# A change to a kernel

A Trainium2 kernel in Tile. Each change is traced through the code before it is run; then its result is given, and at the end why.

## The inputs

From the reference program:

~~~python
D_MODEL = 2048
BATCH = 1
SEQ = 256
DEPTH = 1
EPS = 1e-6
N_BRANCH = 3
BRANCH_WIDTH = D_MODEL // 4
SGU_GROUPS = 8
SGU_GROUP_DIM = BRANCH_WIDTH // SGU_GROUPS
SGU_CHUNK = 128
MOBA_HEADS = 8
MOBA_HEAD_DIM = BRANCH_WIDTH // MOBA_HEADS
MOBA_BLOCK = 256
MOBA_TOPK = 3
MOBA_QBLOCK = 64
POOL_WINDOWS = (2, 4, 8, 16)
POOL_GROUPS = 4
POOL_GROUP_DIM = BRANCH_WIDTH // POOL_GROUPS
IN_SPLIT_POINTS = tuple(BRANCH_WIDTH * i for i in range(1, 7))
IN_WIDTH = 6 * BRANCH_WIDTH + N_BRANCH * D_MODEL
D_FF = 11 * D_MODEL // 4
CONV_WIDTH = 3
N_MOD = 6
kernel_name = "hybrid_sgu_moba_pool_block"
_first_inputs = setup_inputs
_narrow_inputs = setup_inputs
~~~

The reference program's inputs, by name, type and shape:

~~~text
x: float32 [1, 256, 2048]
c: float32 [1, 2048]
g_pre_mix: float32 [1, 2048]
g_post_mix: float32 [1, 2048]
g_pre_ffn: float32 [1, 2048]
g_post_ffn: float32 [1, 2048]
w_ada: float32 [1, 2048, 12288]
b_ada: float32 [1, 12288]
w_in: float32 [1, 2048, 9216]
b_in: float32 [1, 9216]
sgu_norm_g: float32 [1, 512]
sgu_w: float32 [1, 8, 128, 128]
sgu_b: float32 [1, 8, 128]
pool_w: float32 [1, 4, 128, 128]
pool_scale: float32 [1, 512]
w_sgu_out: float32 [1, 512, 2048]
w_moba_out: float32 [1, 512, 2048]
w_pool_out: float32 [1, 512, 2048]
w_out: float32 [1, 2048, 2048]
w_up: float32 [1, 2048, 11264]
w_conv: float32 [1, 3, 11264]
b_conv: float32 [1, 11264]
w_down: float32 [1, 5632, 2048]
~~~

## The kernel

This version passes the check below.

~~~python
from collections import deque
from contextlib import ExitStack
import concourse.bass as bass
import concourse.tile as tile
from concourse import mybir
from concourse.masks import make_identity
from concourse._compat import with_exitstack
F32 = mybir.dt.float32
F32R = mybir.dt.float32r
AF = mybir.ActivationFunctionType
ALU = mybir.AluOpType
AX = mybir.AxisListType
P = 128
T = 256
D = 2048
KT = D // P
BW = 512
NH = 8
HD = 64
DFF = 11 * D // 4
NJ = DFF // BW
EPS = 1e-6
P4_BUFS = 24
RAW_BUFS = 4
HL_BUFS = 6
LOAD_AHEAD = 4
SPLIT_AHEAD = 2
SPLITS = (2, 2, 4, 4, 4)
GATES_PRE = (0, 1)
@with_exitstack
def kernel_body(
    ctx: ExitStack, tc: tile.TileContext,
    x, c, g_pre_mix, g_post_mix, g_pre_ffn, g_post_ffn, w_ada, b_ada, w_in, b_in,
    sgu_norm_g, sgu_w, sgu_b, pool_w, pool_scale, w_sgu_out, w_moba_out, w_pool_out,
    w_out, w_up, w_conv, b_conv, w_down, out,
):
    nc = tc.nc
    x, out = x[0], out[0]
    w_ada, w_in, w_out, w_up, w_down = w_ada[0], w_in[0], w_out[0], w_up[0], w_down[0]
    w_branch = (w_sgu_out[0], w_moba_out[0], w_pool_out[0])
    cp = ctx.enter_context(tc.tile_pool(name="cp", bufs=1))
    pp4 = ctx.enter_context(tc.tile_pool(name="p4", bufs=P4_BUFS))
    raws = ctx.enter_context(tc.tile_pool(name="raws", bufs=RAW_BUFS))
    hls = ctx.enter_context(tc.tile_pool(name="hls", bufs=HL_BUFS))
    accs = ctx.enter_context(tc.tile_pool(name="accs", bufs=4))
    ps_acc = ctx.enter_context(tc.tile_pool(name="ps_acc", bufs=3, space=bass.MemoryType.PSUM))
    ps_misc = ctx.enter_context(tc.tile_pool(name="ps_misc", bufs=2, space=bass.MemoryType.PSUM))
    def p4(name, shape=(4, 256), dt=F32):
        return pp4.tile([P, *shape], dt, name=name, tag="p4")
    def acc_ps(name):
        return ps_acc.tile([P, 4, 256], F32, name=name, tag="acc")
    def misc_ps(name):
        return ps_misc.tile([P, 512], F32, name=name, tag="misc")
    def row512(name):
        return accs.tile([P, 512], F32, name=name, tag="row")
    def bcast(src, off, n):
        return bass.AP(tensor=src.tensor, offset=src.offset + off, ap=[[0, P], [1, n]])
    def rows(src, off, n):
        return bass.AP(tensor=src.tensor, offset=src.offset + off, ap=[[P, n], [1, P]])
    crow = cp.tile([16, P], F32, name="crow")
    nc.sync.dma_start(crow, rows(c, 0, 16))
    xq = {}
    def load_x(q, eng):
        xq[q] = p4(f"x{q}", (2, 512))
        eng.dma_start(xq[q], x[:, q * 512:(q + 1) * 512].rearrange("(a p) n -> p a n", p=P))
    for q in range(4):
        load_x(q, nc.sync)
    t1 = cp.tile([108, P], F32, name="t1")
    t2 = cp.tile([96, P], F32, name="t2")
    nc.scalar.dma_start(t2, rows(b_ada, 0, 96))
    nc.scalar.dma_start(t1[0:16], rows(g_pre_mix, 0, 16))
    nc.scalar.dma_start(t1[16:32], rows(g_pre_ffn, 0, 16))
    nc.scalar.dma_start(t1[32:104], rows(b_in, 0, 72))
    nc.scalar.dma_start(t1[104:108], rows(pool_scale, 0, 4))
    ident = cp.tile([P, P], F32, name="ident")
    make_identity(nc, ident)
    ones = cp.tile([P, P], F32, name="ones")
    nc.vector.memset(ones, 1.0)
    inv32 = cp.tile([P, 1], F32, name="inv32")
    nc.vector.memset(inv32, 1.0 / 32.0)
    eps = cp.tile([P, 1], F32, name="eps")
    nc.vector.memset(eps, EPS)
    crow_s = cp.tile([16, P], F32, name="crow_s")
    nc.scalar.activation(crow_s, crow, AF.Silu)
    cond = cp.tile([P, 16], F32, name="cond")
    pt = misc_ps("pt_c")
    nc.tensor.transpose(pt[:, :16], crow_s, ident[:16, :16])
    nc.vector.tensor_copy(cond, pt[:, :16])
    condrep = cp.tile([P, 16, 32], F32, name="condrep")
    nc.vector.tensor_copy(condrep, cond[:, :, None].to_broadcast([P, 16, 32]))
    cols = cp.tile([P, 108], F32, name="cols")
    bada = cp.tile([P, 96], F32, name="bada")
    gpm, gpf, bin_c, psc = cols[:, 0:16], cols[:, 16:32], cols[:, 32:104], cols[:, 104:108]
    bq = cp.tile([P, 4], F32, name="bq")
    def load_cols():
        pt = misc_ps("pt_t1")
        nc.tensor.transpose(pt[:, :108], t1, ident[:108, :108])
        nc.vector.tensor_copy(cols, pt[:, :108])
        pt = misc_ps("pt_t2")
        nc.tensor.transpose(pt[:, :96], t2, ident[:96, :96])
        nc.vector.tensor_copy(bada, pt[:, :96])
        nc.vector.tensor_scalar(bq, bin_c[:, 8:12], 0.125, None, op0=ALU.mult)
    dist = cp.tile([P, 384], F32, name="dist")
    nc.gpsimd.iota(dist[:, 0:128], pattern=[[-1, 128]], base=0, channel_multiplier=1,
                   allow_small_or_imprecise_dtypes=True)
    nc.gpsimd.iota(dist[:, 128:384], pattern=[[-1, 256]], base=128, channel_multiplier=1,
                   allow_small_or_imprecise_dtypes=True)
    nc.gpsimd.affine_select(out=dist[:, 0:128], in_=dist[:, 0:128], pattern=[[-1, 128]],
                            compare_op=ALU.is_ge, fill=1.0e30, base=0, channel_multiplier=1)
    nc.gpsimd.affine_select(out=dist[:, 128:384], in_=dist[:, 128:384], pattern=[[-1, 256]],
                            compare_op=ALU.is_ge, fill=1.0e30, base=128, channel_multiplier=1)
    rcnt = cp.tile([P, 4, 16], F32, name="rcnt")
    nc.gpsimd.iota(rcnt, pattern=[[0, 4], [1, 16]], base=1, channel_multiplier=0,
                   allow_small_or_imprecise_dtypes=True)
    for gi in range(4):
        nc.vector.tensor_scalar(rcnt[:, gi], rcnt[:, gi], float(2 ** (gi + 1)), None, op0=ALU.min)
    nc.vector.reciprocal(rcnt, rcnt)
    s1 = cp.tile([P, 16], F32, name="s1")
    sh1 = cp.tile([P, 16], F32, name="sh1")
    s2 = cp.tile([P, 16], F32, name="s2")
    sh2 = cp.tile([P, 16], F32, name="sh2")
    late = {}
    def load_mix_params():
        late["bvb"] = bvb = cp.tile([P, 2, 512], F32, name="bvb")
        nc.gpsimd.dma_start(bvb[:, 0], bcast(b_in, 512, 512))
        nc.gpsimd.dma_start(bvb[:, 1], bcast(b_in, 2048, 512))
        late["sng"] = sng = cp.tile([P, 512], F32, name="sng")
        nc.gpsimd.dma_start(sng, bcast(sgu_norm_g, 0, 512))
        late["poolw"] = poolw = cp.tile([P, 4, 128], F32, name="poolw")
        nc.gpsimd.dma_start(poolw, pool_w[0].rearrange("g c d -> c g d"))
        late["bsb"] = bsb = cp.tile([P, 4, 128], F32, name="bsb")
        for half in range(2):
            nc.gpsimd.dma_start(
                bsb[half * 64:half * 64 + 64],
                bass.AP(tensor=sgu_b.tensor, offset=sgu_b.offset + half * 128,
                        ap=[[0, 64], [256, 4], [1, 128]]))
    cv = cp.tile([P, 4, 88], F32, name="cv")
    def load_conv_params():
        for i in range(4):
            t3 = row512(f"t3_{i}")
            src = rows(w_conv, i * 2 * DFF, 88) if i < 3 else rows(b_conv, 0, 88)
            nc.gpsimd.dma_start(t3[:88, :128], src)
            late["t3", i] = t3
    def conv_param_cols():
        pt = misc_ps("pt_t3")
        for i in range(4):
            nc.tensor.transpose(pt[:, i * 88:i * 88 + 88], late["t3", i][:88, :128], ident[:88, :88])
        nc.vector.tensor_copy(cv, pt[:, :352].rearrange("p (a b) -> p a b", a=4))
    def rstd_from_sums(ss, name, n=D):
        r = cp.tile([P, 2], F32, name=name)
        nc.vector.tensor_reduce(r, ss, axis=AX.X, op=ALU.add)
        nc.scalar.activation(r, r, AF.Sqrt, bias=eps, scale=1.0 / n)
        nc.vector.reciprocal(r, r)
        return r
    def sum_squares(src, ss, q):
        for tt in range(2):
            junk = row512("junk")
            nc.scalar.activation(junk, src[:, tt], AF.Square, accum_out=ss[:, tt, q:q + 1])
    def diag_of(r, name):
        d = cp.tile([P, 2, P], F32, name=name, tag="diag")
        for tt in range(2):
            nc.vector.tensor_scalar(d[:, tt], ident, r[:, tt:tt + 1], None, op0=ALU.mult)
        return d
    def scaled_transpose(xq, d, kk, name):
        pt = misc_ps(name)
        for a in range(2):
            for tt in range(2):
                nc.tensor.matmul(pt[:, a * 256 + tt * 128:a * 256 + tt * 128 + 128],
                                 xq[:, tt, (kk + a) * 128:(kk + a + 1) * 128], d[:, tt],
                                 start=True, stop=True)
        return pt
    def split_act(dst_h, dst_l, src):
        nc.scalar.activation(dst_h, src, AF.Copy)
        nc.vector.tensor_tensor(dst_l, src, dst_h.bitcast(F32), op=ALU.subtract)
    def mm_b(ps, w, act, first, last):
        n = len(w)
        for i, (wh, wl) in enumerate(w):
            xh, xl = act(i)
            for nb in range(4):
                s = slice(nb * 128, nb * 128 + 128)
                st = first and i == 0 and nb % 2 == 0
                sp = last and i == n - 1
                nc.tensor.matmul(ps[:, nb], wh[:, s], xh, start=st, stop=False, skip_group_check=True)
                nc.tensor.matmul(ps[:, nb], wh[:, s], xl, start=False, stop=False, skip_group_check=True)
                nc.tensor.matmul(ps[:, nb], wl[:, s], xh, start=False, stop=sp, skip_group_check=True)
    def mm_a(ps, w, act, first, last):
        n = len(w)
        psv = ps.rearrange("p (a b) t -> p a (b t)", a=2)
        for i, (wh, wl) in enumerate(w):
            xh, xl = act(i)
            for tt in range(2):
                s = slice(tt * 128, tt * 128 + 128)
                st = first and i == 0
                sp = last and i == n - 1
                nc.tensor.matmul(psv[:, tt], xh[:, s], wh, start=st, stop=False)
                nc.tensor.matmul(psv[:, tt], xh[:, s], wl, start=False, stop=False)
                nc.tensor.matmul(psv[:, tt], xl[:, s], wh, start=False, stop=sp)
    items = []
    side = deque()
    pending = []
    def w_item(src, k0, nk, c0, *uses):
        w = 512 * len(uses)
        items.append(dict(kind="w", src=src[k0 * P:(k0 + nk) * P, c0:c0 + w], nk=nk, w=w, use=uses))
    def load(it):
        raw = raws.tile([P, 2048], F32, name="raw", tag="raw")
        v = raw[:, :it["nk"] * it["w"]].rearrange("p (k n) -> p k n", n=it["w"])
        nc.sync.dma_start(v, it["src"].rearrange("(k p) n -> p k n", p=P))
        it["raw"] = v
    def prep(it):
        if it["kind"] == "w":
            it["hl"] = []
            for u in range(it["w"] // 512):
                cs = slice(u * 512, u * 512 + 512)
                hl = []
                for k in range(0, it["nk"], 2):
                    n = min(2, it["nk"] - k)
                    h = hls.tile([P, 2, 512], F32R, name="wh", tag="wh")
                    l = hls.tile([P, 2, 512], F32R, name="wl", tag="wl")
                    nc.scalar.activation(h[:, :n], it["raw"][:, k:k + n, cs], AF.Copy)
                    nc.vector.tensor_tensor(l[:, :n], it["raw"][:, k:k + n, cs], h[:, :n].bitcast(F32),
                                            op=ALU.subtract)
                    hl += [(h[:, a], l[:, a]) for a in range(n)]
                it["hl"].append(hl)
        elif it["kind"] == "adad":
            it["use"](it["raw"])
    def fin_col(src, scale, sec, kt0, n):
        ps = misc_ps("fin")
        for i in range(n):
            nc.tensor.matmul(ps[:, i:i + 1], src[:, i * 128:i * 128 + 128], scale,
                             start=True, stop=True)
        b = bada[:, sec * 16 + kt0:sec * 16 + kt0 + n]
        if sec in (1, 4):
            dst, g = (s1, gpm) if sec == 1 else (s2, gpf)
            d = dst[:, kt0:kt0 + n]
            nc.vector.tensor_tensor(d, ps[:, :n], b, op=ALU.add)
            nc.vector.scalar_tensor_tensor(d, d, 1.0, g[:, kt0:kt0 + n], op0=ALU.add, op1=ALU.mult)
        else:
            d = (sh1 if sec == 0 else sh2)[:, kt0:kt0 + n]
            nc.vector.tensor_tensor(d, ps[:, :n], b, op=ALU.add)
    def ada_pe(sec, kt0, n):
        w = n * P
        kc = 16
        while kc * w > 2048:
            kc //= 2
        st = {}
        res = []
        for k0 in range(0, 16, kc):
            def use(raw, k0=k0):
                if k0 == 0:
                    st["ps"] = misc_ps("gemv")
                for kk in range(kc):
                    k = k0 + kk
                    q = k % 4
                    nc.tensor.matmul(st["ps"][q * 32:q * 32 + 32, :w], condrep[:, k], raw[:, kk],
                                     start=k < 4, stop=k >= 12)
                if k0 + kc == 16:
                    r = row512("grow")
                    nc.scalar.activation(r[:, :w], st["ps"][:, :w], AF.Copy)
                    fin_col(r, inv32, sec, kt0, n)
            c0 = sec * D + kt0 * P
            res.append(dict(kind="adap", src=w_ada[k0 * P:(k0 + kc) * P, c0:c0 + w], nk=kc, w=w, use=use))
        return res
    gtg = {}
    def ada_dve(sec, cb):
        st = {}
        res = []
        row = sec in (2, 5)
        for k0 in range(0, 16, 4):
            def use(raw, k0=k0):
                if k0 == 0:
                    st["a"], st["b"] = row512("acca"), row512("accb")
                    if row:
                        nc.vector.memset(st["a"], 0.0)
                        off = sec * D + cb * 512
                        nc.gpsimd.dma_start(st["a"][0:1], bass.AP(
                            tensor=b_ada.tensor, offset=b_ada.offset + off, ap=[[0, 1], [1, 512]]))
                for kk in range(4):
                    k = k0 + kk
                    a = st["b" if k % 2 == 0 else "a"]
                    sc = cond[:, k:k + 1]
                    if k == 0 or (k == 1 and not row):
                        nc.vector.tensor_scalar(a, raw[:, kk], sc, None, op0=ALU.mult)
                    else:
                        nc.vector.scalar_tensor_tensor(a, raw[:, kk], sc, a, op0=ALU.mult, op1=ALU.add)
                if k0 == 12:
                    a = st["a"]
                    nc.vector.tensor_tensor(a, a, st["b"], op=ALU.add)
                    def fin():
                        if row:
                            ps = misc_ps("gtrow")
                            nc.tensor.matmul(ps, ones, a, start=True, stop=True)
                            g = gtg[sec, cb // 2][:, cb % 2]
                            nc.vector.tensor_tensor(g, ps, g, op=ALU.mult)
                        else:
                            fin_col(a, ones[:, 0:1], sec, cb * 4, 4)
                    side.appendleft([fin])
            c0 = sec * D + cb * 512
            res.append(dict(kind="adad", src=w_ada[k0 * P:(k0 + 4) * P, c0:c0 + 512], nk=4, w=512, use=use))
        return res
    def load_gtg(sec):
        src = g_post_mix if sec == 2 else g_post_ffn
        for h in range(2):
            t = p4(f"gtg{sec}_{h}", (2, 512))
            nc.gpsimd.dma_start(t, bcast(src, h * 1024, 1024))
            gtg[sec, h] = t
    ss1 = cp.tile([P, 2, 4], F32, name="ss1")
    xn = {}
    def x_stats():
        for q in range(4):
            sum_squares(xq[q], ss1, q)
        r = rstd_from_sums(ss1, "r1")
        d = diag_of(r, "diag1")
        for q in range(4):
            xn[q] = p4(f"xn{q}")
            for a in range(2):
                pt = scaled_transpose(xq[q], d, a * 2, "ptx")
                nc.vector.tensor_copy(xn[q][:, a * 2:a * 2 + 2].rearrange("p a t -> p (a t)"), pt)
            del xq[q]
    hh, hl = {}, {}
    def make_h(kt0, n):
        q, o = kt0 // 4, kt0 % 4
        if o == 0:
            hh[q], hl[q] = p4(f"hh{q}", dt=F32R), p4(f"hl{q}", dt=F32R)
        v = xn[q][:, o:o + n]
        for i in range(n):
            k = kt0 + i
            nc.vector.tensor_scalar(v[:, i], v[:, i], s1[:, k:k + 1], sh1[:, k:k + 1],
                                    op0=ALU.mult, op1=ALU.add)
        split_act(hh[q][:, o:o + n], hl[q][:, o:o + n], v)
    def h_of(kt0):
        return lambda i: (hh[(kt0 + i) // 4][:, (kt0 + i) % 4], hl[(kt0 + i) // 4][:, (kt0 + i) % 4])
    part = {}
    gate = {}
    def bias4(dst, src, func, col0, scale=1.0, bias=None):
        for nb in range(4):
            b = bin_c[:, col0 + nb:col0 + nb + 1] if bias is None else bias[:, nb:nb + 1]
            nc.scalar.activation(dst[:, nb], src[:, nb], func, bias=b, scale=scale)
    def v2(t):
        return t.rearrange("p (a b) t -> p a (b t)", a=2)
    def fin_block(name):
        p = part[name]
        if name == "u":
            bias4(p, p, AF.Gelu_apprx_tanh, 0)
        elif name == "v":
            nc.vector.tensor_tensor(v2(p), v2(p), late["bvb"][:, 0:1].to_broadcast([P, 2, 512]), op=ALU.add)
            nc.scalar.activation(p, p, AF.Gelu_apprx_tanh)
        elif name == "q":
            bias4(p, p, AF.Identity, 8, scale=0.125, bias=bq)
        elif name == "k":
            bias4(p, p, AF.Identity, 12)
        elif name == "a":
            nc.vector.tensor_tensor(v2(p), v2(p), late["bvb"][:, 1:2].to_broadcast([P, 2, 512]), op=ALU.add)
        elif name == "z":
            bias4(p, p, AF.Identity, 20)
    def gate_name(b, j):
        return f"g{b}{j}"
    def block_cols(name):
        if name[0] == "g":
            return 3072 + int(name[1]) * D + int(name[2]) * 512
        return 512 * "uvqkaz".index(name)
    cur = {}
    def block_use(name, kt0, nk, final, full):
        first = full and kt0 == 0 or not full
        def use(hl_):
            if first:
                cur[name] = acc_ps("ps_" + name)
            ps = cur[name]
            last = final if full else True
            (mm_a if name in "va" else mm_b)(ps, hl_, h_of(kt0), first, last)
            if not last:
                return
            def evac():
                if full:
                    g = gate[name] = p4(name)
                    b, j = int(name[1]), int(name[2])
                    bias4(g, ps, AF.Sigmoid, 24 + b * 16 + j * 4)
                    return
                if kt0 == 0:
                    part[name] = p4("part_" + name)
                    nc.scalar.activation(part[name], ps, AF.Copy)
                else:
                    nc.vector.tensor_tensor(part[name], part[name], ps, op=ALU.add)
                if final and name[0] != "g":
                    fin_block(name)
                elif final:
                    gate[name] = part[name]
            pending.append(evac)
        return use
    def block_items(names, kt0, nk, final, full):
        m = max(1, 4 // nk)
        while names:
            g = [names[0]]
            while len(g) < min(m, len(names)) and block_cols(names[len(g)]) == block_cols(g[0]) + 512 * len(g):
                g.append(names[len(g)])
            w_item(w_in, kt0, nk, block_cols(g[0]), *[block_use(x_, kt0, nk, final, full) for x_ in g])
            names = names[len(g):]
    def presplit_sigmoids(names):
        def f():
            for name in names:
                b, j = int(name[1]), int(name[2])
                bias4(gate[name], gate[name], AF.Sigmoid, 24 + b * 16 + j * 4)
        return f
    yh, yl = {}, {}
    def y_tiles(b):
        yh[b], yl[b] = p4(f"yh{b}", dt=F32R), p4(f"yl{b}", dt=F32R)
    sg = {}
    def sgu_w_load():
        sg["w"] = p4("sguw", (8, 128))
        nc.gpsimd.dma_start(sg["w"], sgu_w[0].rearrange("g t s -> t g s"))
        nc.gpsimd.affine_select(out=sg["w"], in_=sg["w"], pattern=[[0, 8], [-1, 128]],
                                compare_op=ALU.is_ge, fill=0.0, base=0, channel_multiplier=1)
    def sgu_wT():
        sg["wT"] = p4("sguwT", (8, 128))
        for h in range(2):
            pt = misc_ps("pt_w")
            for g in range(4):
                nc.tensor.transpose(pt[:, g * 128:g * 128 + 128], sg["w"][:, h * 4 + g], ident)
            nc.vector.tensor_copy(sg["wT"][:, h * 4:h * 4 + 4].rearrange("p a b -> p (a b)"), pt)
    def sgu_ln():
        gv = v2(part["v"])
        st = cp.tile([P, 2, 6], F32, name="bnst")
        mv = cp.tile([P, 2, 2], F32, name="bnmv")
        for tt in range(2):
            nc.vector.bn_stats(st[:, tt], gv[:, tt])
            nc.vector.bn_aggr(mv[:, tt], st[:, tt])
        rs = cp.tile([P, 2], F32, name="bnrs")
        nc.scalar.activation(rs, mv[:, :, 1], AF.Sqrt, bias=eps)
        nc.vector.reciprocal(rs, rs)
        nm = cp.tile([P, 2], F32, name="bnnm")
        for tt in range(2):
            nc.vector.scalar_tensor_tensor(nm[:, tt:tt + 1], mv[:, tt, 0:1], -1.0, rs[:, tt:tt + 1],
                                           op0=ALU.mult, op1=ALU.mult)
            nc.scalar.activation(gv[:, tt], gv[:, tt], AF.Identity, bias=nm[:, tt:tt + 1],
                                 scale=rs[:, tt:tt + 1])
        nc.vector.tensor_tensor(gv, gv, late["sng"][:, None, :].to_broadcast([P, 2, 512]), op=ALU.mult)
    def sgu_mix():
        vn = v2(part["v"])
        ps = acc_ps("sgu_ps")
        for cch in range(2):
            for g in range(8):
                o = (g % 2) * 64
                nc.tensor.matmul(ps[o:o + 64, g // 2, cch * 128:cch * 128 + 128],
                                 vn[:, cch, g * 64:g * 64 + 64], sg["wT"][:, g],
                                 start=True, stop=True)
        sg["ps"] = ps
    def sgu_fin():
        m = p4("sgu_m")
        for cch in range(2):
            s = slice(cch * 128, cch * 128 + 128)
            nc.vector.tensor_tensor(m[:, :, s], sg["ps"][:, :, s], late["bsb"], op=ALU.add)
        nc.vector.tensor_tensor(m, m, part["u"], op=ALU.mult)
        y_tiles(0)
        split_act(yh[0], yl[0], m)
        del part["u"], part["v"]
    pl = {}
    def pool_sums():
        z = part["z"]
        a, b = p4("pool_a"), p4("pool_b")
        src, bufs = z, (a, b)
        pl["w"] = []
        for lev in range(4):
            k = 1 << lev
            dst = bufs[lev % 2]
            nc.vector.tensor_tensor(dst[:, lev:, k:], src[:, lev:, k:], src[:, lev:, :-k], op=ALU.add)
            nc.scalar.activation(dst[:, lev:, :k], src[:, lev:, :k], AF.Copy)
            pl["w"].append(dst[:, lev])
            src = dst
        pl["p"] = b
    def pool_means():
        z = part["z"]
        hd = cp.tile([P, 4, 16], F32, name="pool_head")
        for gi in range(4):
            w = pl["w"][gi]
            nc.vector.tensor_tensor(hd[:, gi], w[:, :16], rcnt[:, gi], op=ALU.mult)
            nc.vector.scalar_tensor_tensor(w, w, 0.5 ** (gi + 1), z[:, gi], op0=ALU.mult, op1=ALU.subtract)
            nc.vector.tensor_tensor(w[:, :16], hd[:, gi], z[:, gi, :16], op=ALU.subtract)
    def pool_mm():
        ps = pl["ps"] = acc_ps("pool_ps")
        for gi in range(4):
            nc.tensor.matmul(ps[:, gi], late["poolw"][:, gi], pl["w"][gi], start=True, stop=True)
    def pool_fin():
        y = p4("pool_y")
        for gi in range(4):
            nc.vector.tensor_scalar(y[:, gi], pl["ps"][:, gi], psc[:, gi:gi + 1], None, op0=ALU.mult)
        y_tiles(2)
        split_act(yh[2], yl[2], y)
        del part["z"]
        pl.clear()
    at = {}
    def at_alloc():
        at["s1"] = [p4(f"s1_{g}") for g in range(2)]
        at["s0"] = p4("s0", (8, 128))
    def qk_of(h):
        o = (h % 2) * 64
        return part["q"][o:o + 64, h // 2], part["k"][o:o + 64, h // 2]
    def slope(h):
        return -(2.0 ** -(h + 1))
    def at_s1(g):
        ps = [misc_ps(f"at_s1_{par}") for par in range(2)]
        for i in range(2):
            for par in range(2):
                q, k = qk_of(g * 4 + i * 2 + par)
                nc.tensor.matmul(ps[par][:, i * 256:i * 256 + 256], q[:, 128:256], k, start=True, stop=True)
        for par in range(2):
            for i in range(2):
                h = i * 2 + par
                nc.vector.scalar_tensor_tensor(at["s1"][g][:, h], dist[:, 128:384], slope(g * 4 + h),
                                               ps[par][:, i * 256:i * 256 + 256], op0=ALU.mult, op1=ALU.add)
    def at_s0():
        ps = [misc_ps(f"at_s0_{par}") for par in range(2)]
        for i in range(4):
            for par in range(2):
                q, k = qk_of(i * 2 + par)
                nc.tensor.matmul(ps[par][:, i * 128:i * 128 + 128], q[:, 0:128], k[:, 0:128],
                                 start=True, stop=True)
        for par in range(2):
            for i in range(4):
                h = i * 2 + par
                nc.vector.scalar_tensor_tensor(at["s0"][:, h], dist[:, 0:128], slope(h),
                                               ps[par][:, i * 128:i * 128 + 128], op0=ALU.mult, op1=ALU.add)
    at_mx = cp.tile([P, 16], F32, name="at_mx")
    at_sm = cp.tile([P, 16], F32, name="at_sm")
    def at_max():
        for g in range(2):
            nc.vector.tensor_reduce(at_mx[:, g * 4:g * 4 + 4], at["s1"][g], axis=AX.X, op=ALU.max)
        nc.vector.tensor_reduce(at_mx[:, 8:16], at["s0"], axis=AX.X, op=ALU.max)
        nc.vector.tensor_scalar(at_mx, at_mx, -1.0, None, op0=ALU.mult)
    def at_exp(lo, hi):
        for i in range(lo, hi):
            t = at["s1"][i // 4][:, i % 4] if i < 8 else at["s0"][:, i - 8]
            nc.scalar.activation(t, t, AF.Exp, bias=at_mx[:, i:i + 1], accum_out=at_sm[:, i:i + 1])
    def at_norm():
        nc.vector.reciprocal(at_sm, at_sm)
        for i in range(16):
            t = at["s1"][i // 4][:, i % 4] if i < 8 else at["s0"][:, i - 8]
            nc.scalar.activation(t, t, AF.Copy, scale=at_sm[:, i:i + 1])
    def at_pt_alloc():
        at["pt0"] = [p4(f"pt0_{g}") for g in range(2)]
        at["pt1"] = p4("pt1", (8, 128))
    def at_pt0(h0):
        pt = misc_ps("at_pt0")
        for i in range(2):
            h = h0 + i
            nc.tensor.transpose(pt[:, i * 256:i * 256 + 128], at["s0"][:, h], ident)
            nc.tensor.transpose(pt[:, i * 256 + 128:i * 256 + 256], at["s1"][h // 4][:, h % 4, 0:128], ident)
        nc.scalar.activation(at["pt0"][h0 // 4][:, h0 % 4:h0 % 4 + 2].rearrange("p a b -> p (a b)"),
                             pt, AF.Copy)
    def at_pt1(h0):
        pt = misc_ps("at_pt1")
        for i in range(4):
            h = h0 + i
            nc.tensor.transpose(pt[:, i * 128:i * 128 + 128], at["s1"][h // 4][:, h % 4, 128:256], ident)
        nc.scalar.activation(at["pt1"][:, h0:h0 + 4].rearrange("p a b -> p (a b)"), pt, AF.Copy)
    def at_pv(h0):
        va = v2(part["a"])
        if h0 == 0:
            y_tiles(1)
        ps = misc_ps("at_pv")
        for i in range(4):
            h = h0 + i
            o = (h % 2) * 64
            c0 = (i // 2) * 256
            nc.tensor.matmul(ps[o:o + 64, c0:c0 + 256], va[:, 0, h * 64:h * 64 + 64],
                             at["pt0"][h // 4][:, h % 4], start=True, stop=False)
            nc.tensor.matmul(ps[o:o + 64, c0 + 128:c0 + 256], va[:, 1, h * 64:h * 64 + 64],
                             at["pt1"][:, h], start=False, stop=True)
        nb = h0 // 2
        split_act(yh[1][:, nb:nb + 2].rearrange("p a b -> p (a b)"),
                  yl[1][:, nb:nb + 2].rearrange("p a b -> p (a b)"), ps)
    def at_done():
        at.clear()
        del part["q"], part["k"], part["a"]
    mh, ml = {}, {}
    def branch_item(b, j):
        def use(w):
            ps = acc_ps("ps_br")
            mm_b(ps, w, lambda i: (yh[b][:, i], yl[b][:, i]), True, True)
            def evac():
                g = gate[gate_name(b, j)]
                nc.vector.tensor_tensor(g, g, ps, op=ALU.mult)
                if b:
                    g0 = gate[gate_name(0, j)]
                    nc.vector.tensor_tensor(g0, g0, g, op=ALU.add)
                    del gate[gate_name(b, j)]
                if b == 2:
                    mh[j], ml[j] = p4(f"mh{j}", dt=F32R), p4(f"ml{j}", dt=F32R)
                    split_act(mh[j], ml[j], g0)
                    del gate[gate_name(0, j)]
            pending.append(evac)
        w_item(w_branch[b], 0, 4, j * 512, use)
    ss2 = cp.tile([P, 2, 4], F32, name="ss2")
    ss3 = cp.tile([P, 2, 4], F32, name="ss3")
    ss4 = cp.tile([P, 2, 4], F32, name="ss4")
    yg = {}
    x2 = {}
    def out_item(n, kc):
        def use(w):
            if kc == 0:
                cur["o"] = acc_ps("ps_out")
            ps = cur["o"]
            mm_a(ps, w, lambda i: (mh[kc][:, i], ml[kc][:, i]), kc == 0, kc == 3)
            if kc == 3:
                def evac():
                    yg[n] = p4(f"yg{n}", (2, 512))
                    nc.vector.tensor_tensor(yg[n], v2(ps), gtg[2, n // 2][:, n % 2:n % 2 + 1]
                                            .to_broadcast([P, 2, 512]), op=ALU.mult)
                    sum_squares(v2(ps), ss2, n)
                pending.append(evac)
        w_item(w_out, kc * 4, 4, n * 512, use)
    def residual():
        r = rstd_from_sums(ss2, "r2")
        for n in range(4):
            x2[n] = xq[n]
        for tt in range(2):
            for n in range(4):
                nc.vector.scalar_tensor_tensor(x2[n][:, tt], yg[n][:, tt], r[:, tt:tt + 1], x2[n][:, tt],
                                               op0=ALU.mult, op1=ALU.add)
                junk = row512("junk2")
                nc.scalar.activation(junk, x2[n][:, tt], AF.Square, accum_out=ss3[:, tt, n:n + 1])
        r = rstd_from_sums(ss3, "r3")
        late["d2"] = diag_of(r, "diag2")
        yg.clear()
    def make_h2(q):
        hh[q], hl[q] = p4(f"h2h{q}", dt=F32R), p4(f"h2l{q}", dt=F32R)
        hf = p4(f"h2f{q}")
        for a in range(2):
            pt = scaled_transpose(x2[q], late["d2"], a * 2, "ptx2")
            for i in range(2):
                o = a * 2 + i
                k = q * 4 + o
                src = pt[:, i * 256:i * 256 + 256]
                nc.scalar.activation(hf[:, o], src, AF.Identity, scale=s2[:, k:k + 1], bias=sh2[:, k:k + 1])
                nc.scalar.activation(hh[q][:, o], src, AF.Identity, scale=s2[:, k:k + 1], bias=sh2[:, k:k + 1])
                nc.vector.tensor_tensor(hl[q][:, o], hf[:, o], hh[q][:, o].bitcast(F32), op=ALU.subtract)
    zc = {}
    ah, al = {}, {}
    y2 = {}
    def up_item(j, half, kc):
        c0 = half * DFF + j * 512
        key = (j, half)
        def use(w):
            if kc == 0:
                cur[key] = acc_ps("ps_up")
            if j == 0 and half == 0:
                make_h2(kc)
            ps = cur[key]
            mm_b(ps, w, h_of(kc * 4), kc == 0, kc == 3)
            if kc == 3:
                del cur[key]
                def conv(nb):
                    def f():
                        if nb == 0:
                            zc[key] = p4(f"zc{half}")
                        z = zc[key]
                        m = half * (NJ * 4) + j * 4 + nb
                        nc.scalar.activation(z[:, nb], ps[:, nb], AF.Identity, scale=cv[:, 2, m:m + 1],
                                             bias=cv[:, 3, m:m + 1])
                        nc.vector.scalar_tensor_tensor(z[:, nb, 1:], ps[:, nb, :-1], cv[:, 1, m:m + 1],
                                                       z[:, nb, 1:], op0=ALU.mult, op1=ALU.add)
                        nc.vector.scalar_tensor_tensor(z[:, nb, 2:], ps[:, nb, :-2], cv[:, 0, m:m + 1],
                                                       z[:, nb, 2:], op0=ALU.mult, op1=ALU.add)
                        if nb == 3 and half == 0:
                            nc.scalar.activation(z, z, AF.Gelu_apprx_tanh)
                        if nb == 3 and half == 1:
                            g = zc.pop((j, 0))
                            nc.vector.tensor_tensor(z, g, z, op=ALU.mult)
                            ah[j], al[j] = p4("ah", dt=F32R), p4("al", dt=F32R)
                            split_act(ah[j], al[j], z)
                            del zc[key]
                    return f
                side.append([conv(0), conv(1)])
                side.append([conv(2), conv(3)])
        w_item(w_up, kc * 4, 4, c0, use)
    def down_item(j, n):
        def use(w):
            ps = acc_ps("ps_dn")
            mm_a(ps, w, lambda i: (ah[j][:, i], al[j][:, i]), True, True)
            def evac():
                if j == 0:
                    y2[n] = p4(f"y2_{n}", (2, 512))
                    nc.scalar.activation(y2[n], v2(ps), AF.Copy)
                else:
                    nc.vector.tensor_tensor(y2[n], y2[n], v2(ps), op=ALU.add)
                if j == NJ - 1:
                    sum_squares(y2[n], ss4, n)
                    nc.vector.tensor_tensor(y2[n], y2[n], gtg[5, n // 2][:, n % 2:n % 2 + 1]
                                            .to_broadcast([P, 2, 512]), op=ALU.mult)
                if n == 3:
                    del ah[j], al[j]
            pending.append(evac)
        w_item(w_down, j * 4, 4, n * 512, use)
    def finish():
        r = rstd_from_sums(ss4, "r4")
        for n in range(4):
            for tt in range(2):
                nc.vector.scalar_tensor_tensor(x2[n][:, tt], y2[n][:, tt], r[:, tt:tt + 1], x2[n][:, tt],
                                               op0=ALU.mult, op1=ALU.add)
                (nc.sync if tt else nc.scalar).dma_start(
                    out[tt * P:(tt + 1) * P, n * 512:(n + 1) * 512], x2[n][:, tt])
    def call(fn):
        items.append(dict(kind="call", use=fn))
    def mix(a, b):
        global_n = len(a)
        res, bi = [], 0
        for i, it in enumerate(a):
            res.append(it)
            want = (i + 1) * len(b) // global_n
            res += b[bi:want]
            bi = want
        return res + b[bi:]
    def take_items(fn):
        n = len(items)
        fn()
        res = items[n:]
        del items[n:]
        return res
    pre = list("uvqkaz") + [gate_name(b, j) for b in range(3) for j in GATES_PRE]
    starts = [sum(SPLITS[:i]) for i in range(len(SPLITS))]
    call(load_cols)
    call(x_stats)
    items += ada_pe(1, 0, SPLITS[0]) + ada_pe(0, 0, SPLITS[0])
    call(lambda: make_h(0, SPLITS[0]))
    for i, n in enumerate(SPLITS):
        final = i == len(SPLITS) - 1
        def blocks(names):
            block_items(names, starts[i], n, final, False)
        if not final:
            k2, n2 = starts[i + 1], SPLITS[i + 1]
            items += mix(take_items(lambda: blocks(pre)), ada_pe(1, k2, n2) + ada_pe(0, k2, n2))
            call(lambda k2=k2, n2=n2: make_h(k2, n2))
            if i == 0:
                call(load_mix_params)
                call(sgu_w_load)
        else:
            blocks(pre[:6])
            call(lambda: side.extend([
                [sgu_wT], [sgu_ln, pool_sums], [sgu_mix, at_alloc], [sgu_fin, lambda: at_s1(0)],
                [lambda: at_s1(1)], [at_s0], [pool_means], [at_max, lambda: at_exp(0, 16), pool_mm],
                [pool_fin, at_norm], [at_pt_alloc, lambda: at_pt0(0), lambda: at_pt0(2)],
                [lambda: at_pt0(4), lambda: at_pt0(6)], [lambda: at_pt1(0), lambda: at_pt1(4)],
                [lambda: at_pv(0)], [lambda: at_pv(4)], [at_done],
                [presplit_sigmoids([gate_name(b, j) for j in GATES_PRE for b in range(3)])],
            ]))
            blocks(pre[6:])
    rest = [j for j in range(4) if j not in GATES_PRE]
    def gate_full(j):
        for b in range(3):
            for kc in range(4):
                block_items([gate_name(b, j)], kc * 4, 4, kc == 3, True)
    def phase_mix():
        for j in rest[:-1]:
            gate_full(j)
        for j in list(GATES_PRE) + rest[:-1]:
            for b in range(3):
                branch_item(b, j)
        gate_full(rest[-1])
        for b in range(3):
            branch_item(b, rest[-1])
    ada2 = []
    for sec in (4, 3, 2):
        for cb in range(4):
            ada2 += ada_dve(sec, cb)
    main = take_items(phase_mix)
    wo = take_items(lambda: [out_item(n, kc) for n in range(4) for kc in range(4)])
    main = main + wo
    merged = mix(main[:-3], ada2)
    call(lambda: side.append([lambda: load_gtg(2)]))
    pos = next(i for i, it in enumerate(merged) if it is wo[0])
    merged.insert(pos, dict(kind="call", use=lambda: (load_conv_params(), [load_x(q, nc.gpsimd) for q in range(4)])))
    merged.insert(pos + 4, dict(kind="call", use=conv_param_cols))
    items += merged + main[-3:]
    call("flush")
    call(residual)
    def up_block(j):
        for half in range(2):
            for kc in range(4):
                up_item(j, half, kc)
    def down_block(j):
        for n in range(4):
            down_item(j, n)
    def ffn():
        up_block(0)
        for j in range(1, NJ):
            up_block(j)
            down_block(j - 1)
        down_block(NJ - 1)
    ff = take_items(ffn)
    ada3 = []
    for cb in range(4):
        ada3 += ada_dve(5, cb)
    ff.insert(8, dict(kind="call", use=lambda: load_gtg(5)))
    items += ff[:12] + mix(ff[12:80], ada3) + ff[80:]
    call("flush")
    call(finish)
    stream = [it for it in items if it["kind"] != "call"]
    state = {"l": 0, "p": 0, "u": 0}
    def flush():
        for f in pending:
            f()
        pending.clear()
    for it in items:
        if it["kind"] == "call":
            if it["use"] == "flush":
                flush()
                while side:
                    for f in side.popleft():
                        f()
            else:
                it["use"]()
            continue
        u = state["u"]
        while state["l"] < min(len(stream), u + LOAD_AHEAD + 1):
            load(stream[state["l"]])
            state["l"] += 1
        while state["p"] < min(len(stream), u + SPLIT_AHEAD + 1):
            prep(stream[state["p"]])
            state["p"] += 1
        flush()
        if it["kind"] == "w":
            for f, hl_ in zip(it["use"], it["hl"]):
                f(hl_)
        elif it["kind"] == "adap":
            it["use"](it["raw"])
        it.pop("hl", None)
        it.pop("raw", None)
        state["u"] += 1
        if it["kind"] == "w" and side:
            for f in side.popleft():
                f()
_INS = ['x', 'c', 'g_pre_mix', 'g_post_mix', 'g_pre_ffn', 'g_post_ffn', 'w_ada', 'b_ada', 'w_in', 'b_in',
        'sgu_norm_g', 'sgu_w', 'sgu_b', 'pool_w', 'pool_scale', 'w_sgu_out', 'w_moba_out', 'w_pool_out',
        'w_out', 'w_up', 'w_conv', 'b_conv', 'w_down']
_OUTS = [((1, 256, 2048), 'float32')]
def kernel(**inputs):
    import numpy as _np
    import concourse.bacc as _bacc
    import concourse.tile as _tile
    from concourse import mybir as _mybir
    from concourse.bass_utils import run_bass_kernel_spmd as _run
    nc = _bacc.Bacc("TRN2", target_bir_lowering=False, num_devices=1)
    arrays, args = {}, []
    for name in _INS:
        a = _np.ascontiguousarray(inputs[name])
        arrays[f"in_{name}_dram"] = a
        args.append(nc.dram_tensor(f"in_{name}_dram", a.shape, _mybir.dt.from_np(a.dtype), kind="ExternalInput").ap())
    for i, (shape, dtype) in enumerate(_OUTS):
        dt = _mybir.dt.from_np(_np.dtype(dtype))
        args.append(nc.dram_tensor(f"out_{i}_dram", shape, dt, kind="ExternalOutput").ap())
    with _tile.TileContext(nc) as tc:
        kernel_body(tc, *args)
    r = _run(nc, [arrays], core_ids=[0])
    got = tuple(r.results[0][f"out_{i}_dram"] for i in range(len(_OUTS)))
    return got[0]
~~~

## The check

Each version is built for the chip and then run in the instruction-level simulator with its race detector on. The run must end, and the outputs must be finite and agree with the reference within bounds. A version can fail by a data race, a semaphore race, a deadlock, NaN or inf, wrong values, a read of memory that it has not written, or a refusal by the build. The simulator fills memory that was never written with NaN and refuses most reads of bytes that still belong to an earlier tile. Tile gives a tile its slot at its first write; tiles of one tag take their slots in the order in which the code first writes them, while other ready work may be reordered; a deadlock over slots is found when the kernel is built.

## Change 1, to the kernel above

~~~diff
--- before.py
+++ after.py
@@ -20,13 +20,16 @@
 DFF = 11 * D // 4
 NJ = DFF // BW
 EPS = 1e-6
-P4_BUFS = 24
+P4_BUFS = 22
 RAW_BUFS = 4
 HL_BUFS = 6
 LOAD_AHEAD = 4
 SPLIT_AHEAD = 2
 SPLITS = (2, 2, 4, 4, 4)
 GATES_PRE = (0, 1)
+ADA2 = tuple((sec, cb) for sec in (4, 3, 2) for cb in range(4))
+ADA2_PE = ()
+ADA2_CUTS = (0, 0)
 @with_exitstack
 def kernel_body(
     ctx: ExitStack, tc: tile.TileContext,
@@ -300,7 +303,7 @@
     def load_gtg(sec):
         src = g_post_mix if sec == 2 else g_post_ffn
         for h in range(2):
-            t = p4(f"gtg{sec}_{h}", (2, 512))
+            t = cp.tile([P, 2, 512], F32, name=f"gtg{sec}_{h}", tag=f"gtg{h}")
             nc.gpsimd.dma_start(t, bcast(src, h * 1024, 1024))
             gtg[sec, h] = t
     ss1 = cp.tile([P, 2, 4], F32, name="ss1")
@@ -716,6 +719,9 @@
         return res
     pre = list("uvqkaz") + [gate_name(b, j) for b in range(3) for j in GATES_PRE]
     starts = [sum(SPLITS[:i]) for i in range(len(SPLITS))]
+    ada2 = []
+    for i, (sec, cb) in enumerate(ADA2):
+        ada2 += ada_pe(sec, cb * 4, 4) if i in ADA2_PE else ada_dve(sec, cb)
     call(load_cols)
     call(x_stats)
     items += ada_pe(1, 0, SPLITS[0]) + ada_pe(0, 0, SPLITS[0])
@@ -726,12 +732,19 @@
             block_items(names, starts[i], n, final, False)
         if not final:
             k2, n2 = starts[i + 1], SPLITS[i + 1]
-            items += mix(take_items(lambda: blocks(pre)), ada_pe(1, k2, n2) + ada_pe(0, k2, n2))
+            extra = []
+            if i == len(SPLITS) - 2:
+                extra = ada2[:ADA2_CUTS[0]]
+                del ada2[:ADA2_CUTS[0]]
+            items += mix(take_items(lambda: blocks(pre)), ada_pe(1, k2, n2) + ada_pe(0, k2, n2) + extra)
             call(lambda k2=k2, n2=n2: make_h(k2, n2))
+            if i == 1:
+                call(lambda: load_gtg(2))
             if i == 0:
                 call(load_mix_params)
                 call(sgu_w_load)
         else:
+            pos = len(items)
             blocks(pre[:6])
             call(lambda: side.extend([
                 [sgu_wT], [sgu_ln, pool_sums], [sgu_mix, at_alloc], [sgu_fin, lambda: at_s1(0)],
@@ -742,6 +755,9 @@
                 [presplit_sigmoids([gate_name(b, j) for j in GATES_PRE for b in range(3)])],
             ]))
             blocks(pre[6:])
+            n1 = ADA2_CUTS[1]
+            items[pos:] = mix(items[pos:], ada2[:n1])
+            del ada2[:n1]
     rest = [j for j in range(4) if j not in GATES_PRE]
     def gate_full(j):
         for b in range(3):
@@ -756,15 +772,10 @@
         gate_full(rest[-1])
         for b in range(3):
             branch_item(b, rest[-1])
-    ada2 = []
-    for sec in (4, 3, 2):
-        for cb in range(4):
-            ada2 += ada_dve(sec, cb)
     main = take_items(phase_mix)
     wo = take_items(lambda: [out_item(n, kc) for n in range(4) for kc in range(4)])
     main = main + wo
     merged = mix(main[:-3], ada2)
-    call(lambda: side.append([lambda: load_gtg(2)]))
     pos = next(i for i, it in enumerate(merged) if it is wo[0])
     merged.insert(pos, dict(kind="call", use=lambda: (load_conv_params(), [load_x(q, nc.gpsimd) for q in range(4)])))
     merged.insert(pos + 4, dict(kind="call", use=conv_param_cols))
~~~

### Trace

1. Hunks in order.
   - `P4_BUFS` goes from 24 to 22, so tag `p4` has 22 slots of 4096 bytes.
   - New constants `ADA2`, `ADA2_PE = ()` and `ADA2_CUTS = (0, 0)`.
   - `load_gtg` takes its two tiles from `cp` (bufs=1), with tags `gtg0` and `gtg1`.
   - `ada2` is built earlier, through `ADA2`.
   - `extra` is added to the mix of split 3, and `load_gtg(2)` is called after split 1.
   - In the final split, `items[pos:]` is re-mixed with `ada2[:n1]`.
   - The old `ada2` loop and the side entry for `load_gtg(2)` go.

2. Do the cuts move any item? `ADA2` lists sections 4, 3, 2 with cb 0..3, as before. `i in ADA2_PE` is false for every i, so all go to `ada_dve`. `ada2[:0]` is empty, and `del ada2[:0]` removes nothing. With an empty second list, `mix(items[pos:], [])` gives want = 0 on each trip and returns the same list, the `side.extend` call included. `ada2` keeps 48 entries. Closed.

3. Is `ada_dve` usable where it is now called? It is defined above, and it reads `cond`, `gtg` and `side` only inside `use`. Closed.

4. Space: `p4` loses 2 × 4096 bytes and `cp` gains 2 × 4096 bytes. The growth is 0.

5. Is `gtg` written before it is read? The DMA is queued after split 1. The first read is `nc.vector.tensor_tensor(g, ps, g, op=ALU.mult)` in the section 2 `fin`, during the merged phase. It finds `gtg[2, cb // 2]` present, and Tile tracks the dependency. Closed.

6. Can `gtg5_0` take the single slot of `gtg2_0`? The last readers of `gtg[2, ·]` are the `out_item` evacuations. The `"flush"` call runs the last of them before `residual`, and `load_gtg(5)` sits at `ff.insert(8)`, later still. The release does not depend on the new tile. The section 5 items start after `ff[:12]`, so their key exists. Closed.

7. Do 22 slots hold the early phases? `pre` has 6 block names and 6 gates, so 12 `part_` tiles. After `make_h(0, 2)` the live tiles are xn 4, hh/hl 2 and, after split 0, the 12 parts and `sguw`: 19. The worst early point is `make_h(12, 4)`. There xn3 (1), hh0..hh3 and hl0..hl3 (8), parts (12) and `sguw` (1) make 22. This fits exactly. `sgu_wT` needs hh/hl 8, parts 12, `sguw` and `sguwT`: 22 again.

8. The next new tiles are `pool_a` and `pool_b` in `pool_sums`. In code order the live set is hh/hl 8, parts 12, `sguwT` and `pool_a`: 22, and `pool_b` is the 23rd. Is this already a cycle? `sgu_mix` reads `sguwT` and `part["v"]` and writes a PSUM `acc` tile, with no new `p4` tile. Tile may run it while `pool_b` waits, and that frees two slots. So this place alone is not a cycle.

9. `sgu_fin` follows. Live are hh/hl 8, q, k, a, z, gates 6, `pool_a`, `pool_b`, `sgu_m` and `yh0`: 22, with u released. `yl0` is the 23rd, and its writer reads `sgu_m`. Another way out exists: `pool_means` works in place and `pool_mm` writes only PSUM, so both pool tiles and z can be freed early. `pool_ps` follows the PSUM tiles of g11, g20, g21 and g02 in tag `acc`; the first three evacuate into existing parts. Not a cycle by itself either.

10. Now the place without that help. The final-split gate items pop side entries 0 to 5. The w items of gate g02 (kc 0..3) pop `pool_means`, then `at_max` with `pool_mm`, then `[pool_fin, at_norm]`, then `[at_pt_alloc, at_pt0(0), at_pt0(2)]`. By `pool_fin` the most favourable live set is:
    - hh/hl: 8, since `gate_full(2)` and `gate_full(3)` still read them all;
    - `part["a"]`: 1, read by `at_pv`;
    - pre-gates g00, g01, g10, g11, g20, g21: 6;
    - `yh0`, `yl0`: 2, read by `branch_item(0, j)` up to j = 3;
    - `s1_0`, `s1_1`, `s0`: 3, read by the transposes.
    
    That is 20. `pool_y` makes 21 and `yh2` 22. `yl2` is the 23rd, and the subtract that writes it also reads `pool_y` and `yh2`.

11. Can anything release a slot before `yl2`?
    - `s0` and `s1_*` end in `at_pt0` and `at_pt1`, whose copies write `pt0_0`, `pt0_1` and `pt1`, which are later `p4` tiles.
    - `part["a"]` ends in `at_pv`, which needs those tiles.
    - The gates end only after branches 1 and 2, which need `yh1` and `yl2`.
    - hh/hl end in g23. The `acc` tag has 3 slots, and the evacuations of g02, g12 and g22 write new `p4` tiles, so the matmuls of `gate_full(3)` cannot get PSUM.
    - `yh0` ends after `gate_full(3)`.
    
    Every release lies behind a tile first written after `yl2`. The cycle is closed.

12. Does the count agree with 24 in the passing code? `yl2` is 23 there, and `pool_y` then frees one. `pt0_0` is 23. If the gate evacuation g02 lands before `pt0_1`, the strict code-order count gives 25, above the passing constant. Without g02 at that point `pt0_1` is 24, and `pt1` is 24 after `s0` ends. So the count matches 24 only if g02 is placed later than the code writes it; the printed lines do not settle this placement, and it leaves some doubt about the model. With g02 out of the account, the pinned pool and attention sequence still needs 24, two above 22.

13. Did the moved `gtg` tiles free anything here? The old `load_gtg(2)` was appended to `side` behind all the attention entries. At steps 10 to 12 it held no `p4` slot, so moving it to `cp` does not lower this peak. It lowers only later phases.

14. Other classes: no new operand form appears. `gtg` stays fp32 in SBUF and is read by VectorE beside a PSUM operand. The Trainium skill's PSUM page allows one tensor input from PSUM on VectorE, and only one is used. No semaphore is handwritten.

15. Weighing: the refactor of `ada2` is neutral and the `gtg` move is sound. The fault is the slot count of `p4`: in attention and pooling 23 to 24 tiles must be alive against 22 slots, with no `gtg` tile among them. The build is expected to find the circular wait over slots. The remaining doubt is how freely the scheduler can reorder first writes, as step 12 shows.

Verdict before the run: it deadlocks (chance of passing: 19 in 100).

### Result

The version deadlocked.

~~~text
DeadlockException: Deadlock detected!
Tile gtg5_0_7392 (needed by I-7393, InstDMACopy from kernel.py::307) is waiting for a slot of tag 'gtg0' of pool 'cp' (bufs=1); all of that tag's slots are held by gtg2_0_1164.
Tile gtg5_1_7394 (needed by I-7395, InstDMACopy from kernel.py::307) is waiting for a slot of tag 'gtg1' of pool 'cp' (bufs=1); all of that tag's slots are held by gtg2_1_1166.
Tile yl2_3680 (needed by I-3682, InstTensorTensor from kernel.py::177) is waiting for a slot of tag 'p4' of pool 'p4' (bufs=22); all of that tag's slots are held by hh0_303, hh1_1156, hh2_1907, hh3_2654, hl0_304, hl1_1157, hl2_1908, hl3_2655, part_a_486, part_g00_567, part_g01_569, part_g10_623, part_g11_625, part_g20_698, part_g21_700, pool_y_3674, s0_3229, s1_0_3227, s1_1_3228, yh0_3294, yh2_3679, yl0_3295.
Tile fin_3850 (needed by I-3851, InstMatmult from kernel.py::232) is waiting for a slot of tag 'misc' of pool 'ps_misc' (bufs=2); all of that tag's slots are held by at_pt0_3767, at_pt0_3773.
Tile ps_br_4417 (needed by I-4418, InstMatmult from kernel.py::186) is waiting for a slot of tag 'acc' of pool 'ps_acc' (bufs=3); all of that tag's slots are held by ps_g02_3465, ps_g12_3801, ps_g22_4110.
Tile acca_4475 (needed by I-4478, InstTensorScalarPtr from kernel.py::285) is waiting for a slot of tag 'row' of pool 'accs' (bufs=4); all of that tag's slots are held by acca_3458, acca_3859, acca_4168, accb_4476.
Tile wh_4551 (needed by I-4553, InstActivation from kernel.py::222) is waiting for a slot of tag 'wh' (without tag= or offset=, a tile's tag is its name) of pool 'hls' (bufs=6); all of that tag's slots are held by wh_4315, wh_4319, wh_4409, wh_4413, wh_4484, wh_4488.
Tile raw_4549 (needed by I-4550, InstDMACopy from kernel.py::210) is waiting for a slot of tag 'raw' (without tag= or offset=, a tile's tag is its name) of pool 'raws' (bufs=4); all of that tag's slots are held by raw_4395, raw_4473, raw_4482, raw_4541.
[cut]
~~~

## Trying a fix

Steps 10 and 11 found it: `yl2_3680` (line 177) waits on tag `p4`, bufs=22, held by the twenty listed tiles plus `pool_y_3674` and `yh2_3679`. `P4_BUFS = 22` is the fault. The passing count needs restoring, with 8192 bytes found elsewhere. The message is cut.

~~~diff
--- before.py
+++ after.py
@@ -21,6 +21,6 @@
 NJ = DFF // BW
 EPS = 1e-6
-P4_BUFS = 22
-RAW_BUFS = 4
+P4_BUFS = 24
+RAW_BUFS = 3
 HL_BUFS = 6
 LOAD_AHEAD = 4
~~~

With 24 slots `p4` has the passing count and serves fewer tiles, since `gtg` stays in `cp`. One `raw` slot of 8192 bytes pays for the two `p4` slots, so the space total is unchanged. The risk is three `raw` slots: item n is prepared at use n-2, and slot n-3 is released by use n-3. A pass is likely. Chance of passing: 88 in 100.

The patched version passed the check.

The pass confirms that 24 `p4` slots suffice with `gtg` in `cp`; it does not test 23, and the patched version was not run on a chip. The patch cures the fault by restoring two slots. The only waits that it adds are those of the `raw` loads, which now share three slots instead of four. It gives up the change's smaller `p4` and one `raw` buffer, so loads may run less far ahead.

## Why change 1 failed

The deciding rule is from the check's text: a tile takes its slot at its first write, and first writes within one tag keep code order. Before the change 24 slots protected pooling and attention. The old `load_gtg(2)` stood in `side` behind them, so its move to `cp` lowered nothing at this peak. The `gtg5` waits are consequences of the same cycle.

On a chip. The build stops while the instructions are being ordered, so no program exists and nothing reaches a chip.

The trace in hindsight. The forecast was right, and steps 10 and 11 decided it. Step 12 is false where it claims that the count matches 24 only if `g02` is placed later than the code writes it, and that the printed lines do not settle the placement. They do: the `flush()` of the item after `g02`'s kc 3 writes `g02`, after `at_pt0(2)` and before `at_pt0(4)`. In strict code order the recount gives 23 at `pt0_0`, 24 with `g02` and 25 at `pt0_1`. But first writes within a tag keep code order, while other ready work may be reordered: the transposes of `at_pt0(6)`, the last readers of `s0`, need only a second `misc` tile and may run before the copy that first writes `pt0_1`. With `s0` released, `pt0_1` is the 24th. In the same way `s1_0` can end before `pt1` is written, so `pt1` is the 24th, and once `s1_1` has ended too, `pt0_0` can end before `yh1` is written, so `yl1` is the 24th. The 24 slots of the passing kernel and of the patched version therefore fit with `g02` in its place. For the same reason step 12's closing figure, that the sequence without `g02` still needs 24, is too high: the 23 tiles at `yl2` already exceed 22. The failing result stops at `yl2`, so the verdict does not rest on step 12. Step 6's order of `gtg` tiles is not contradicted: `gtg5_0` waits because the readers of `gtg2_0` sit behind the cycle.

To carry over. When a pool's `bufs` is cut because some tiles moved elsewhere, list the tiles alive at each later first write in code order, leave out those whose last readers can run before that write, and check that the moved tiles were alive at that peak; if they were not, the move pays for nothing there.
